# A change to a kernel

A Trainium2 kernel in raw Bass. Each change is traced through the code before it is run; then its result is given, and at the end why.

## The inputs

From the reference program:

~~~python
D_MODEL = 1024
BATCH = 1
SEQ = 256
DEPTH = 2
CTX_LEN = 256
GRID_W = 64
RMS_EPS = 1e-6
L2_EPS = 1e-6
ROPE_THETA = 10000.0
Q_BLOCK = 128
HEAD_DIM = 64
ATTN_SCALE = HEAD_DIM ** -0.5
DIFF_HEADS = 4
DIFF_V_DIM = 2 * HEAD_DIM
GQA_Q_HEADS = 8
GQA_KV_HEADS = 2
GQA_REP = GQA_Q_HEADS // GQA_KV_HEADS
DIFF_QK_W = DIFF_HEADS * 2 * HEAD_DIM
DIFF_V_W = DIFF_HEADS * DIFF_V_DIM
GQA_Q_W = GQA_Q_HEADS * HEAD_DIM
GQA_KV_W = GQA_KV_HEADS * HEAD_DIM
ATTN_SPLIT_IDX = (DIFF_QK_W, 2 * DIFF_QK_W, 2 * DIFF_QK_W + DIFF_V_W,
                  2 * DIFF_QK_W + DIFF_V_W + GQA_Q_W,
                  2 * DIFF_QK_W + DIFF_V_W + GQA_Q_W + GQA_KV_W)
ATTN_IN_W = 2 * DIFF_QK_W + DIFF_V_W + GQA_Q_W + 2 * GQA_KV_W
ATTN_OUT_W = DIFF_V_W + GQA_Q_W
GDN_HEADS = 8
GDN_HEAD_DIM = 128
GDN_W = GDN_HEADS * GDN_HEAD_DIM
GDN_CONV_K = 4
GDN_CONV_LEFT = 2
GDN_CHUNK = 64
GDN_IN_W = 4 * GDN_W + 4 * GDN_HEADS
FFN_HIDDEN = -(-8 * D_MODEL // (3 * 256)) * 256
~~~

The reference program's inputs, by name, type and shape:

~~~text
x: float32 [1, 256, 1024]
c: float32 [1, 1024]
ctx: float32 [1, 256, 1024]
c_ctx: float32 [1024]
ada_w: float32 [2, 1024, 6144]
ada_b: float32 [2, 6144]
norm_g: float32 [2, 4, 1024]
attn_w_in: float32 [1, 1024, 2304]
attn_w_out: float32 [1, 1024, 1024]
diff_lambda: float32 [1, 4, 64]
diff_subln_g: float32 [1, 128]
gqa_qk_g: float32 [1, 2, 64]
gdn_w_in: float32 [1, 1024, 4128]
gdn_conv_w: float32 [1, 4, 3072]
gdn_a_log: float32 [1, 2, 8]
gdn_dt_bias: float32 [1, 2, 8]
gdn_norm_g: float32 [1, 128]
gdn_w_out: float32 [1, 1024, 1024]
ffn_w_gate_up: float32 [2, 1024, 5632]
ffn_w_down: float32 [2, 2816, 1024]
~~~

## The kernel

This version passes the check below. Parts that the changes do not touch are left out, as marked.

~~~python
from contextlib import ExitStack
import numpy as np
import concourse.bass as bass
from concourse import mybir
F32 = mybir.dt.float32
F32R = mybir.dt.float32r
BF16 = mybir.dt.bfloat16
ALU = mybir.AluOpType
ACT = mybir.ActivationFunctionType
AXIS_X = mybir.AxisListType.X
P = 128
D = 1024
KT = D // P
CTX, LAT = 256, 256
T = CTX + LAT
STREAMS = ((0, CTX), (CTX, T))
GRID_W = 64
# ... lines 18 to 20 left out
HEAD = 64
DIFF_HEADS = 4
GQA_HEADS = 8
GQA_KV = 2
# ... lines 25 to 32 left out
BLOCK = 32
C_IDENT, C_ONES, C_TRIF, C_TRIB = 0, 128, 256, 384
C_HALF = 512
C_EPS = 514
C_ONE = 515
# ... lines 38 to 41 left out
C_N = 1288
R_NORM, R_C, R_SUB, R_GDN, R_QKG, R_N = 0, 64, 80, 81, 82, 84
def shape_tables():
# ... lines 45 to 55 left out
    rows, cols = (n // GRID_W).astype(np.float32), (n % GRID_W).astype(np.float32)
# ... lines 57 to 70 left out
ADA_WIDTH = 512
ADA_TILES = 2
ADA_STRIPS = 4
ADA_FIRST = 4
ADA_ROUNDS = KT // ADA_TILES
ADA_GROUPS = 6 * D // ADA_WIDTH
# ... lines 77 to 83 stand in the diff
GDN_STEPS = ([("ab", 0)] + [("k", h) for h in range(GH)]
             + [(kind, h) for h in range(GH) for kind in "vqz"])
CONV_TILES = [s for s in GDN_STEPS if s[0] in "kvq"]
CONV_CHANNEL = {"q": 0, "k": GH, "v": 2 * GH}
SCALED_BY_VECTOR = {"pre": (1, 4), "post": (1, 3, 6)}
DOWN_PARTS = ((0, 8), (8, 16), (16, FT))
def stat_at(n):
# ... lines 91 to 105 stand in the diff
    return step if d == 0 else (1, 0, 3, 2)[step]
def ada_after(phase, step):
    if phase == "start":
        return list(range(16))
# ... lines 110 to 117 stand in the diff
    before = [n // ADA_ROUNDS - 1] if n % ADA_ROUNDS == 0 and n and n - 1 not in flush else []
    return before, [n // ADA_ROUNDS] if n in flush else []
def stream():
    out = [("ada", n) for n in ada_after("start", 0)]
    for n, (kind, t) in enumerate(QKV_STEPS):
        out += [("qkv", kind, t)] + [("ada", a) for a in ada_after("qkv", n)]
    for n in range(len(ATT_UNITS)):
        out += [("ada", a) for a in ada_after("att", n)]
    out += [("attout", m) for m in range(KT)]
    for layer in range(2):
# ... lines 128 to 134 stand in the diff
def backbone(nc, x, c, ctx, c_ctx, ada_w, ada_b, norm_g, attn_w_in, attn_w_out, diff_lambda,
             diff_subln_g, gqa_qk_g, gdn_w_in, gdn_conv_w, gdn_a_log, gdn_dt_bias, gdn_norm_g,
             gdn_w_out, ffn_w_gate_up, ffn_w_down, tables, out):
    with ExitStack() as stack:
# ... lines 139 to 141 left out
        def at(name, shape, dtype, offset):
            return nc.alloc_sbuf_tensor_at(name, [P] + shape, dtype, offset=offset)[:]
# ... lines 144 to 148 left out
        N_RAW, N_SPLIT = 8, 3
# ... lines 150 to 159 left out
        BIG = top[0]
# ... lines 161 to 172 left out
        stats = place("stats", [4, 6])
# ... lines 174 to 176 left out
        tab = place("tab", [C_N])
# ... lines 178 to 182 left out
        ident, ones = tab[:, C_IDENT:C_IDENT + P], tab[:, C_ONES:C_ONES + P]
        block_ones, rotation = tab[:, C_BLOCK:C_BLOCK + P], tab[:, C_ROT:C_ROT + P]
        cosT, sinT = tab[:, C_COS:C_COS + LAT], tab[:, C_SIN:C_SIN + LAT]
        tri = [tab[:, C_TRIF:C_TRIF + P], tab[:, C_TRIB:C_TRIB + P]]
        eps, one = tab[:, C_EPS:C_EPS + 1], tab[:, C_ONE:C_ONE + 1]
        tok = at("tok", [4, D], F32, BIG)
        rowsA = at("rowsA", [P], F32, BIG + 16384)
        rowsB = at("rowsB", [P], F32, BIG + 16896)
# ... lines 191 to 201 stand in the diff
        qk_sq = at("qk_sq", [2, T], F32, BIG + 77824)
        qk_cosed = at("qk_cosed", [2, LAT], F32, BIG + 81920)
        qk_sined = at("qk_sined", [2, LAT], F32, BIG + 83968)
        v_fm = at("v_fm", [2, T], F32, BIG + 86016)
        s_tmp = at("s_tmp", [2, T], F32, scr)
        a_tmp = at("a_tmp", [2, T], F32, scr + 4096)
        k_fm = at("k_fm", [GH, T], F32, BIG)
        v_tok = at("v_tok", [GH, 4, P], F32, BIG + 16384)
        q_fm = at("q_fm", [GH, LAT], F32, BIG + 32768)
        z_fm = at("z_fm", [GH, LAT], F32, BIG + 40960)
# ... lines 212 to 231 left out
        read_squares = at("read_squares", [2, 2, LAT], F32, BIG + 16384)
        read_t = at("read_t", [2, 2, LAT], F32, BIG + 20480)
        read_rstd = at("read_rstd", [2, 2 * LAT], F32, BIG + 24576)
# ... lines 235 to 237 left out
        pre_rstd, pre_sq, _ = norm_views("pre", BIG + 73728)
        post_views = [norm_views("post0", BIG + 73728), norm_views("post1", H_BASE + 16384),
                      norm_views("post2", BIG + 73728), norm_views("post3", H_BASE + 16384)]
        y_views = [at("y0", [KT, T], F32, BIG), at("y1", [KT, T], F32, H_BASE),
# ... lines 242 to 249 stand in the diff
        products_done = sem("products_done")
        evacuated = [sem(f"evacuated{n}") for n in range(8)]
        raw_in = [sem(f"raw_in{n}") for n in range(N_RAW)]
        w_hi_ready, w_lo_ready = sem("w_hi_ready"), sem("w_lo_ready")
# ... lines 254 to 263 left out
        qk_normed, qk_cos, qk_roped, qk_out = sem("qk_normed"), sem("qk_cos"), sem("qk_roped"), sem("qk_out")
        max_ready, probs_ready, o_scaled = sem("max_ready"), sem("probs_ready"), sem("o_scaled")
# ... lines 266 to 286 left out
        if LAST_SUB < 2:
            chunks = [k for k in chunks if k[0] == "ada" or k[0] in ("qkv", "attout") or k[1] == 0]
        where = {key: n for n, key in enumerate(chunks)}
        split_chunks = [key for key in chunks if key[0] != "ada"]
        split_no = {key: n for n, key in enumerate(split_chunks)}
        def ahead(key, stop=None):
            last = len(split_chunks) - 1 if stop is None else split_no[stop]
            return min(split_no[key] + 2, last)
# ... lines 295 to 301 stand in the diff
            eng.wait_ge(raw_in[where[key] % N_RAW], landed[where[key]])
        def wait_product(eng, job):
            eng.wait_ge(products_done, done_at[job])
        def wait_evacuated(eng, job):
            bank, turn = turn_of[job]
            eng.wait_ge(evacuated[bank], turn)
        def release(ins, job):
            ins.then_inc(evacuated[turn_of[job][0]], 1)
        def bank(job):
            return banks[turn_of[job][0]]
# ... lines 312 to 324 left out
        def wait_scaled(eng, norm, i, k):
            on_vector = k in SCALED_BY_VECTOR[norm]
            tiles = scaled_tiles(norm, on_vector)
            eng.wait_ge(scaled[norm, on_vector], i * len(tiles) + tiles.index(k) + 1)
        def scale_pre(eng, i, k, on_vector):
# ... lines 330 to 332 left out
            (nc.vector if on_vector else nc.gpsimd).tensor_tensor(
                h_work[:, k, lo:T], xT[:, k, lo:T], pre_rstd[:, lo:T],
                ALU.mult).then_inc(scaled["pre", on_vector], 1)
        def scale_post(eng, i, k, on_vector):
# ... lines 337 to 339 left out
            (nc.vector if on_vector else nc.gpsimd).tensor_tensor(
                y_views[i][:, k, lo:T], y_views[i][:, k, lo:T], post_views[i][0][:, lo:T],
                ALU.mult).then_inc(scaled["post", on_vector], 1)
# ... lines 343 to 347 left out
        def units(ap):
            return ap.rearrange("p (u n) -> p u n", n=P)
# ... lines 350 to 399 left out
        def rows(block, count=1):
# ... lines 401 to 408 left out
        def core_jobs():
            jobs = [("kt", 0), ("kt", 1), ("vt", GH - 1), ("kt", 2), ("kt", 3), ("turn", 0)]
# ... lines 411 to 426 left out
        def gdn_tensor(pe, take, finish, project, to_tokens):
            def step(n):
# ... lines 429 to 433 left out
            def decays(bank_list):
                dsts = [take(("E",) + b, "extra") for b in bank_list]
# ... lines 436 to 487 left out
            FOUR = [(d, q) for q in range(2) for d in range(2)]
            def off_diagonal(half):
                jobs = [("Z32", d, half, q) for d, q in FOUR]
                dsts = [take(job, "core") for job in jobs]
# ... lines 492 to 499 left out
            def join_32(half):
                jobs = [("T32", d, half, q) for d, q in FOUR]
                dsts = [take(job, "core") for job in jobs]
# ... lines 503 to 516 left out
            def level_64(kind, c):
                dsts = [take((kind, d, c), "core") for d in range(2)]
# ... lines 519 to 531 left out
            for job in core_jobs():
# ... lines 533 to 573 left out
                elif kind in ("KS", "VN", "S", "O"):
# ... lines 575 to 585 left out
                    elif kind == "S":
# ... lines 587 to 590 left out
                        if s == 0:
                            wait_evacuated(pe, ("kt", GH - 1))
# ... lines 593 to 598 left out
                    for i in range(4):
                        part, h = dst[:, i * P:(i + 1) * P], 4 * hq + i
                        slot = d * GH + h
# ... lines 602 to 641 left out
        def gdn_scalar(act, link, split_to, rstd, preload_logs):
            act.wait_ge(pads_ready, 1)
            for n in range(LAST + 1):
# ... lines 645 to 676 left out
                if n == 1:
# ... lines 678 to 683 left out
                    nc.scalar.activation(gates[:, 2], gates[:, 2], ACT.Ln, bias=one).then_inc(gate_exp, 1)
# ... lines 685 to 713 left out
            for job in core_jobs():
# ... lines 715 to 751 left out
                elif kind == "VN":
                    s, d, hq = job[1:]
                    c = scan_chunk(d, s)
                    if s == 2 and (d, hq) == GROUPS[0]:
                        act.wait_ge(q_decayed, 4)
                        nc.scalar.activation(q_fm, q_fm, ACT.Square, scale=P * RMS_EPS ** 0.5).then_inc(q_squared, 1)
                        nc.scalar.activation(z_fm, z_fm, ACT.Copy, scale=colsA[:, R_GDN:R_GDN + 1]).then_inc(z_ready, 1)
# ... lines 759 to 763 left out
                    if s < CHUNKS - 1:
                        for i in range(4):
                            slot = d * GH + 4 * hq + i
# ... lines 767 to 770 left out
                    if s >= LAT_CHUNK:
                        for i in range(4):
                            slot = d * GH + 4 * hq + i
# ... lines 774 to 794 left out
        def gdn_vector(dve, link, split_to):
# ... lines 796 to 817 left out
            def solve_step(j):
# ... lines 819 to 823 left out
                ins = nc.vector.tensor_tensor(blocks[:, :, below, known], blocks[:, :, below, known], product, ALU.add)
# ... lines 825 to 834 left out
            def turn_scale(d):
                dve.wait_ge(inverse_in, d + 1)
                nc.vector.tensor_tensor(blocks[:, d], blocks[:, d],
                                        neg_d2b[d].unsqueeze(1 if d else 2).to_broadcast([P, BLOCK, BLOCK]),
                                        ALU.mult).then_inc(blocks_scaled, 1)
# ... lines 840 to 848 left out
            for n in range(LAST + 1):
# ... lines 850 to 860 left out
                if n == 2:
                    dve.wait_ge(gate_exp, 1)
                    link(nc.vector.tensor_tensor(gates[:, 1], gates[:, 1], gates[:, 2], ALU.add))
                    nc.vector.scalar_tensor_tensor(out=log_decay, in0=gates[:, 1], scalar=-1.0,
                                                   in1=alog_row.unsqueeze(1).to_broadcast([P, CHUNKS, 2 * GH]),
                                                   op0=ALU.mult, op1=ALU.mult).then_inc(gate_sp, 1)
                if n == 3:
# ... lines 868 to 875 left out
                    nc.vector.tensor_scalar(cum_both[:, :, :, 1, :], spread, -1.0, None, ALU.mult).then_inc(cum_ready, 1)
# ... lines 877 to 882 left out
                if u is not None:
# ... lines 884 to 887 left out
                    src = conv_in[u % 2][:, lo // CTX:2, :]
                    for j in (0, 1, 3):
                        ins = nc.vector.scalar_tensor_tensor(out=dst, in0=src[:, :, j:j + CTX], scalar=conv_tap(u, j),
# ... lines 891 to 906 left out
                if n == 16:
# ... lines 908 to 913 left out
                    nc.vector.tensor_tensor(end_scale, d2, wl, ALU.mult).then_inc(unit_gates, 1)
# ... lines 915 to 922 left out
            for job in core_jobs():
# ... lines 924 to 926 left out
                elif kind == "T32":
                    half = job[1]
                    for d, q in [(d, q) for q in range(2) for d in range(2)]:
                        one_bank = ("T32", d, half, q)
                        b = 2 * q + d
                        src = bank(one_bank).rearrange("p (u n) -> p u n", n=BLOCK)
# ... lines 933 to 971 left out
                elif kind == "S":
# ... lines 973 to 977 left out
                    else:
                        dve.wait_ge(state_decayed, decayed_at[s, d, hq])
                        ins = nc.vector.tensor_tensor(state[:, slots, :], units(bank(job)), state[:, slots, :], ALU.add)
                    release(ins, job)
                elif kind == "O":
# ... lines 983 to 987 left out
                    else:
                        wait_evacuated(dve, ("O", s - 1, 1 - d, hq))
                        ins = nc.vector.tensor_tensor(dst, dst, units(bank(job)), ALU.add)
# ... lines 991 to 995 left out
        def read_out(dve, link, pair):
# ... lines 997 to 1002 left out
            nc.vector.tensor_tensor(t, o_heads(pair), read_rstd[:, pair % 2].rearrange("p (h n) -> p h n", h=2),
                                    ALU.mult).then_inc(read32, 1)
# ... lines 1005 to 1008 left out
        def gdn_gpsimd(pool, link, split_o):
# ... lines 1010 to 1032 left out
            def decay_queries(d):
                for hq in range(2):
                    for c in range(LAT_CHUNK, CHUNKS):
                        wait_evacuated(pool, ("RL", c, d, hq))
                    nc.gpsimd.tensor_tensor(q_dec[d][hq], q_dec[d][hq], q_fm[:, 4 * hq:4 * hq + 4, :],
                                            ALU.mult).then_inc(q_decayed, 1)
# ... lines 1039 to 1060 left out
            for s, d, hq in decayed_list:
# ... lines 1062 to 1066 left out
                nc.gpsimd.tensor_tensor(state[:, slots, :], state[:, slots, :], by, ALU.mult).then_inc(state_decayed, 1)
            pool.wait_ge(z_ready, 1)
            for pair in range(READS):
# ... lines 1070 to 1072 left out
                nc.gpsimd.tensor_tensor(o_heads(pair), o_heads(pair), z_fm[:, 2 * pair:2 * pair + 2, :],
                                        ALU.mult).then_inc(gated, 1)
# ... lines 1075 to 1081 left out
        def _(pe):
            jobs = [0]
            def finish(ins, job):
                jobs[0] += 1
                done_at[job] = jobs[0]
                ins.then_inc(products_done, 1)
            def take(job, ring="work"):
                b = RINGS[ring][taken[ring] % len(RINGS[ring])]
                taken[ring] += 1
                if used[b]:
                    pe.wait_ge(evacuated[b], used[b])
                used[b] += 1
                turn_of[job] = (b, used[b])
# ... lines 1095 to 1101 stand in the diff
                finish(m, ("mod", group))
            def ada(ids):
                for n in ids:
                    if n == 0:
                        pe.wait_ge(silu_ready, 1)
                        pe.wait_ge(ada_cleared, 1)
                    before, after = ada_turns(n)
                    for group in before:
                        turn_rows(group)
                    wait_raw(pe, ("ada", n))
                    w = raw_slot(("ada", n)).rearrange("p (t a) m -> p t (a m)", t=ADA_TILES)
                    for t in range(ADA_TILES):
                        k = n % ADA_ROUNDS * ADA_TILES + t
                        strip = 32 * (k % ADA_STRIPS)
                        m = nc.tensor.matmul(banks[0][strip:strip + 2, :], silu_c[:, k, :], w[:, t, :],
                                             start=(k < ADA_STRIPS), stop=(k >= KT - ADA_STRIPS))
                    finish(m, ("ada", n))
                    for group in after:
                        turn_rows(group)
# ... lines 1121 to 1129 left out
            def weights(key):
# ... lines 1131 to 1133 left out
                slot = (w_hi[n % N_SPLIT], w_lo[where[key] % N_RAW])
# ... lines 1135 to 1159 left out
            def post_norm(i):
# ... lines 1161 to 1163 left out
                finish(nc.tensor.matmul(dst[:, lo:T], ones, post_views[i][2][:, lo:T],
# ... lines 1165 to 1169 left out
                        pe.wait_ge(o_lo_ready, base)
                    project((name, m), ("y", i, m), first_out(i))
            def ffn(layer):
                i = 2 * layer + 1
# ... lines 1174 to 1179 stand in the diff
                        w = weights(("down", layer, m, part))
                        def hidden_there(k):
                            pe.wait_ge(act_hi_ready, layer * FT + k + 1)
                            pe.wait_ge(act_lo_ready, layer * FT + k + 1)
# ... lines 1184 to 1186 left out
                        finish(last, ("down", layer, m, part))
                    done_at[("y", i, m)] = jobs[0]
# ... lines 1189 to 1203 left out
            for n in range(len(QKV_STEPS) + 2):
# ... lines 1205 to 1208 left out
                if 0 < n <= len(QKV_STEPS) and QKV_STEPS[n - 1] in V_TILES:
                    step = QKV_STEPS[n - 1]
                    wait_evacuated(pe, ("qkv",) + step)
                    to_tokens(("v_turned",) + step, v_fm[:, V_TILES.index(step) % 2, :])
                for u in stat_at(n):
                    wait_evacuated(pe, ("qkv",) + QK_TILES[u])
                    finish(nc.tensor.matmul(take(("qk_stat", u), "side"), block_ones, qk_sq[:, u % 2, :],
                                            start=True, stop=True), ("qk_stat", u))
                for u in rotate_at(n):
                    if u in NORMED:
                        pe.wait_ge(qk_normed, NORMED.index(u) + 1)
                    else:
                        wait_evacuated(pe, ("qkv",) + QK_TILES[u])
                    dst = take(("rot", u))
# ... lines 1223 to 1258 stand in the diff
                    ada(ada_after("att", n))
                if 2 <= n < len(ATT_UNITS) + 2:
                    turn(n - 2)
                if 3 <= n < len(ATT_UNITS) + 3:
                    values(n - 3)
                if n in SUBLN_AT:
                    h = SUBLN_AT.index(n)
                    wait_evacuated(pe, ("o", h))
                    finish(nc.tensor.matmul(take(("o_stat", h)), ones, o_sq, start=True, stop=True),
# ... lines 1268 to 1290 left out
        def _(act):
            chain = [0]
            splits = [0]
            def link(ins):
                chain[0] += 1
                ins.then_inc(act_chain, 1)
                act.wait_ge(act_chain, chain[0])
            def split_to(n):
                while splits[0] <= n:
# ... lines 1300 to 1304 left out
                    tiles, w = chunk_shape(key)
                    nc.scalar.activation(w_hi[m % N_SPLIT][:, 0:tiles, 0:w], raw_slot(key)[:, 0:tiles, 0:w],
                                         ACT.Copy).then_inc(w_hi_ready, 1)
# ... lines 1308 to 1351 left out
            def ffn(layer):
                i = 2 * layer + 1
                lo = first_token(i)
                for n in range(2 * FT):
# ... lines 1356 to 1358 left out
                    if n % 2 == 0:
                        wait_product(act, key)
                        if n >= 4:
                            wait_evacuated(act, ("gate", layer, n - 3))
                        release(nc.scalar.activation(s_tmp[:, j % 2, lo:T], bank(key)[:, lo:T], ACT.Silu), key)
                    else:
                        wait_evacuated(act, key)
                        nc.scalar.activation(act_hi[:, n // 2, lo:T], a_tmp[:, j % 2, lo:T],
                                             ACT.Copy).then_inc(act_hi_ready, 1)
# ... lines 1368 to 1386 left out
            for dst, src in row_dmas:
                act.dma_start(dst, src).then_inc(rows_in, 16)
# ... lines 1389 to 1395 left out
            for n in range(len(QKV_STEPS) + 2):
                if n < len(QKV_STEPS):
                    key = ("qkv",) + QKV_STEPS[n]
                    split_to(ahead(key, LAST_QKV))
                    if QKV_STEPS[n] in QK_TILES:
                        u = QK_TILES.index(QKV_STEPS[n])
                        wait_product(act, key)
                        if u >= 3:
                            act.wait_ge(qk_out, u - 2)
# ... lines 1405 to 1409 left out
                    else:
# ... lines 1411 to 1414 left out
                        release(nc.scalar.activation(v_fm[:, v % 2, :], bank(key), ACT.Copy), key)
                for u in stat_at(n):
                    rstd(qk_sq[:, u % 2, :], bank(("qk_stat", u)), ("qk_stat", u), 1.0 / HEAD)
            for n in range(len(ATT_UNITS) + 4):
# ... lines 1419 to 1456 stand in the diff
            out_project(0, "attout")
            post_norm(0)
            pre_norm(1)
# ... lines 1460 to 1470 left out
        def _(dve):
            chain = [0]
            splits = [0]
            def link(ins):
                chain[0] += 1
                ins.then_inc(dve_chain, 1)
                dve.wait_ge(dve_chain, chain[0])
            def split_to(n):
                while splits[0] <= n:
                    m = splits[0]
                    key = split_chunks[m]
                    tiles, w = chunk_shape(key)
# ... lines 1483 to 1487 left out
            def take_mods(group):
                layer, g = divmod(group, ADA_GROUPS)
                part, half = divmod(g, 2)
                job, tiles = ("mod", group), ADA_WIDTH // P
# ... lines 1492 to 1497 left out
                if part % 3 and half:
# ... lines 1499 to 1502 left out
                    nc.vector.scalar_tensor_tensor(out=dst, in0=dst, scalar=float(part % 3 == 1), in1=gain,
                                                   op0=ALU.add, op1=ALU.mult).then_inc(mods_ready, 1)
            def ada(ids):
                for n in ids:
                    before, after = ada_turns(n)
                    for group in before:
                        take_mods(group)
                    if n % ADA_ROUNDS == ADA_ROUNDS - 1:
                        wait_product(dve, ("ada", n))
                        if n >= ADA_ROUNDS:
                            wait_product(dve, ("mod", n // ADA_ROUNDS - 1))
                        nc.vector.tensor_copy(ada_rows, banks[0]).then_inc(rows_ready, 1)
                    for group in after:
                        take_mods(group)
# ... lines 1517 to 1549 left out
            def ffn(layer):
                i = 2 * layer + 1
                lo = first_token(i)
                for n in range(2 * FT):
                    split_to(ahead(("gate", layer, n)))
                    if n % 2:
                        j = layer * FT + n // 2
                        key = ("gate", layer, n)
                        wait_product(dve, key)
                        wait_evacuated(dve, ("gate", layer, n - 1))
                        if n >= 5:
# ... lines 1561 to 1566 stand in the diff
            nc.vector.memset(banks[0], 0.0).then_inc(ada_cleared, 1)
            for n, (cols, count) in enumerate(((colsA, R_N), (ada_bias, 2 * 6 * KT), (conv_cols, 4 * 3 * GH))):
                wait_product(dve, ("cols", n))
                release(nc.vector.tensor_copy(cols[:, 0:count], bank(("cols", n))[:, 0:count]), ("cols", n))
            lam_pairs = lam_row.rearrange("p (a b d) -> p a b d", a=2, b=2)
            link(nc.vector.tensor_tensor(lam_pairs[:, :, 0, :], lam_pairs[:, :, 0, :], lam_pairs[:, :, 1, :],
                                         ALU.mult))
# ... lines 1574 to 1577 left out
            nc.vector.tensor_scalar(sub_gain, colsA[:, R_SUB:R_SUB + 1], 1.0 - LAM_INIT, None,
                                    ALU.mult).then_inc(lam_ready, 1)
# ... lines 1580 to 1585 left out
            for n in range(len(QKV_STEPS) + 2):
                if n < len(QKV_STEPS):
                    kind, t = QKV_STEPS[n]
                    split_to(ahead(("qkv", kind, t), LAST_QKV))
                    ada(ada_after("qkv", n))
                if 0 < n <= len(QKV_STEPS) and QKV_STEPS[n - 1] in V_TILES:
                    kind, t = QKV_STEPS[n - 1]
# ... lines 1593 to 1605 stand in the diff
                    nc.vector.scalar_tensor_tensor(out=qk_n[:, u % 3, :], in0=qk_n[:, u % 3, :], scalar=gain,
                                                   in1=qk_sq[:, u % 2, :], op0=ALU.mult,
                                                   op1=ALU.mult).then_inc(qk_normed, 1)
                for u in rotate_at(n):
# ... lines 1610 to 1612 left out
                    release(nc.vector.tensor_tensor(qk_sined[:, u % 2, :], bank(("rot", u))[:, 0:LAT], sinT,
                                                    ALU.mult), ("rot", u))
                    wait_evacuated(dve, ("rot", u))
                    dve.wait_ge(qk_cos, u + 1)
# ... lines 1617 to 1637 stand in the diff
                    dve.wait_ge(lam_ready, 1)
                link(nc.vector.tensor_tensor(stats[:, n % 4, 5:6], stats[:, n % 4, 5:6], lam_two[:, 4:5], ALU.mult))
                nc.vector.scalar_tensor_tensor(out=p[:, 0, :], in0=p[:, 1, :], scalar=stats[:, n % 4, 5:6],
                                               in1=p[:, 0, :], op0=ALU.mult, op1=ALU.add).then_inc(probs_ready, 1)
            def split_o(tile):
                nc.vector.tensor_copy(h_hi[:, tile, :], o_sb[:, tile, :]).then_inc(o_hi_ready, 1)
            for n in range(len(ATT_UNITS) + 4):
                if n < len(ATT_UNITS):
                    maxima(n)
                    ada(ada_after("att", n))
                if 1 <= n < len(ATT_UNITS) + 1:
                    normalize(n - 1)
# ... lines 1650 to 1660 stand in the diff
                    nc.vector.scalar_tensor_tensor(out=o_sb[:, h, :], in0=o_sb[:, h, :], scalar=sub_gain,
                                                   in1=o_sq, op0=ALU.mult, op1=ALU.mult).then_inc(o_scaled, 1)
                    dve.wait_ge(o_scaled, h + 1)
                    split_o(h)
            for m in range(KT):
                split_to(ahead(("attout", m)))
# ... lines 1667 to 1687 left out
        def _(pool):
            chain = [0]
            def link(ins):
                chain[0] += 1
                ins.then_inc(pool_chain, 1)
                pool.wait_ge(pool_chain, chain[0])
# ... lines 1694 to 1708 left out
            def split_o(tile, src, lo):
                nc.gpsimd.tensor_tensor(h_lo[:, tile, lo:T], src, h_hi[:, tile, lo:T].bitcast(F32),
                                        ALU.subtract).then_inc(o_lo_ready, 1)
            pre_norm(0)
            for n in range(len(QKV_STEPS) + 2):
                for u in rotate_at(n):
                    if u in NORMED:
                        pool.wait_ge(qk_normed, NORMED.index(u) + 1)
                    else:
                        wait_evacuated(pool, ("qkv",) + QK_TILES[u])
                    if u >= 2:
                        pool.wait_ge(qk_roped, u - 1)
                    nc.gpsimd.tensor_tensor(qk_cosed[:, u % 2, :], qk_n[:, u % 3, CTX:T], cosT,
                                            ALU.mult).then_inc(qk_cos, 1)
                    pool.wait_ge(qk_roped, u + 1)
# ... lines 1724 to 1733 stand in the diff
                split_o(tile, o_sb[:, tile, :], 0)
            post_norm(0)
            pre_norm(1)
            ffn(0)
            post_norm(1)
            if LAST_SUB == 3:
                pre_norm(2)
                gdn_gpsimd(pool, link, split_o)
# ... lines 1742 to 1746 left out
        def _(sp):
            def columns(w, lo, width=P):
                return w[:, lo:lo + width].rearrange("(k p) m -> p k m", p=P)
            def source(key):
                kind = key[0]
                if kind == "ada":
                    layer, n = divmod(key[1], ADA_GROUPS * ADA_ROUNDS)
                    group, part = divmod(n, ADA_ROUNDS)
                    rows = slice(part * ADA_TILES * P, (part + 1) * ADA_TILES * P)
                    return columns(ada_w[layer][rows, :], group * ADA_WIDTH, ADA_WIDTH)
# ... lines 1757 to 1764 stand in the diff
                if kind == "down":
                    a, b = DOWN_PARTS[key[3]]
                    return columns(ffn_w_down[key[1]][a * P:b * P, :], key[2] * P)
                if kind == "gdn":
                    col = {"q": 0, "k": GW, "v": 2 * GW, "z": 3 * GW, "ab": 4 * GW}[key[1]]
                    return columns(gdn_w_in[0], col + key[2] * P, chunk_shape(key)[1])
                return columns(gdn_w_out[0], key[1] * P)
            vec = lambda a, n: a.rearrange("(r p) -> r p", p=P)
            sp.dma_start(tab, tables).then_inc(tables_in, 16)
            sp.dma_start(tok[:, 0:2, :], ctx[0].rearrange("(t p) d -> p t d", p=P)).then_inc(tok_in, 16)
            sp.dma_start(tok[:, 2:4, :], x[0].rearrange("(t p) d -> p t d", p=P)).then_inc(tok_in, 16)
            for n, key in enumerate(chunks):
                if n >= N_RAW:
                    last = chunks[n - N_RAW]
                    wait_product(sp, split_job(last))
                if key[0] == "gdnout":
                    if n % N_RAW == Z_SLOT:
                        wait_product(sp, ("T32", 1, 1, 1))
                    elif n % N_RAW in (INVERSE_SLOT, INVERSE_SLOT + 1):
                        wait_product(sp, ("Z64", 1, CHUNKS - 1))
                    elif n % N_RAW in (TURNED_SLOT, TURNED_SLOT + 1):
                        wait_product(sp, ("T64", 1, CHUNKS - 1))
                    elif n % N_RAW in (Q_DEC_SLOT, Q_DEC_SLOT + 1):
                        wait_product(sp, ("O", CHUNKS - 1, 1, 1))
                slot, done = w_raw[n % N_RAW], raw_in[n % N_RAW]
                if key[:2] == ("qkv", "gq"):
                    for g in range(GQA_KV):
# ... lines 1792 to 1797 stand in the diff
                    sp.dma_start(dst[:, 0:src.shape[1], 0:src.shape[2]], src).then_inc(done, 16)
            for t in range(LAT // P):
                for half in range(2):
                    wait_evacuated(sp, ("out", t, half))
                sp.dma_start(out[0, t * P:(t + 1) * P, :], out_sb[:, t, :]).then_inc(out_stored, 16)
            sp.wait_ge(out_stored, 16 * (LAT // P))
ROW_DMAS = 12
# ... lines 1805 to 1810 stand in the diff
    if key[0] in ("ada", "gate", "down", "qkv", "gdn"):
        return key
    return ("y", 0 if key[0] == "attout" else 2, key[1])
_INS = ['x', 'c', 'ctx', 'c_ctx', 'ada_w', 'ada_b', 'norm_g', 'attn_w_in', 'attn_w_out', 'diff_lambda',
        'diff_subln_g', 'gqa_qk_g', 'gdn_w_in', 'gdn_conv_w', 'gdn_a_log', 'gdn_dt_bias', 'gdn_norm_g',
        'gdn_w_out', 'ffn_w_gate_up', 'ffn_w_down']
def kernel(**inputs):
# ... lines 1818 to 1824 left out
    for name, a in given + [("tables", shape_tables())]:
        arrays[f"in_{name}"] = a
        args.append(nc.dram_tensor(f"in_{name}", a.shape, _mybir.dt.from_np(a.dtype), kind="ExternalInput").ap())
    args.append(nc.dram_tensor("out_0", (1, LAT, D), F32, kind="ExternalOutput").ap())
# ... lines 1829 to 1831 left out
~~~

## The check

Each version is built for the chip and then run in the instruction-level simulator with its race detector on. The run must end, and the outputs must be finite and agree with the reference within bounds. A version can fail by a data race, a semaphore race, a deadlock, NaN or inf, wrong values, a read of memory that it has not written, or a refusal by the build. The simulator fills memory that was never written with NaN and refuses most reads of bytes that still belong to an earlier tile.

## Change 1, to the kernel above

~~~diff
--- before.py
+++ after.py
@@ -77,7 +77,7 @@
 ADA_N = 2 * ADA_GROUPS * ADA_ROUNDS
 QKV_STEPS = ([("gk", 0), ("gv", 0)] + [("dk", t) for t in range(4)] + [("dv", t) for t in range(4)]
              + [("dq", t) for t in range(4)] + [("gq", t) for t in range(4)])
-ATT_UNITS = [(head, qb) for head in range(DIFF_HEADS + GQA_HEADS) for qb in range(T // P)]
+ATT_UNITS = [(tile, qb) for tile in range(KT) for qb in range(T // P)]
 QK_TILES = [s for s in QKV_STEPS if s[0] not in ("gv", "dv")]
 V_TILES = [s for s in QKV_STEPS if s[0] in ("gv", "dv")]
 NORMED = [u for u, s in enumerate(QK_TILES) if s[0] in ("gk", "gq")]
@@ -91,15 +91,10 @@
     return [u for u in NORMED if QKV_STEPS.index(QK_TILES[u]) == n - 1]
 def rotate_at(n):
     return [u for u, s in enumerate(QK_TILES) if QKV_STEPS.index(s) == n - (2 if u in NORMED else 1)]
-ATT_PAIR = {n: n - n // 3 - 1 for n in range(len(ATT_UNITS)) if n % 3}
-def maps_of(head):
-    if head < DIFF_HEADS:
-        return [(head, 0, 1 + head), (head, 1, 1 + head)]
-    g, r = divmod(head - DIFF_HEADS, GQA_HEADS // GQA_KV)
-    return [(DIFF_HEADS + r, g, 0)]
-def map_no(n, m):
-    pairs = min(n, DIFF_HEADS * 4)
-    return n + pairs + m
+def key_tile(tile):
+    return 1 + tile if tile < DIFF_HEADS else 0
+def turned_maps(tile):
+    return range(1 if tile < DIFF_HEADS else 2)
 def keys_of(qb):
     return T if qb >= CTX // P else CTX
 def scan_chunk(d, step):
@@ -110,8 +105,10 @@
     pair = lambda base, m: [base + 2 * m, base + 2 * m + 1]
     if phase == "qkv" and step % 2:
         return pair(16, step // 2)
-    if phase == "att" and step % 3 and ATT_PAIR[step] < 31:
-        return pair(34, ATT_PAIR[step])
+    if phase == "att" and step % 4:
+        return pair(34, step - step // 4 - 1)
+    if phase == "gate0" and step % 2 and step < 14:
+        return pair(82, step // 2)
     return []
 def ada_turns(n):
     flush = (ada_after("start", 0)[-1], ADA_N - 1)
@@ -128,7 +125,7 @@
         if layer:
             out += [("gdn", kind, t) for kind, t in GDN_STEPS] + [("gdnout", m) for m in range(KT)]
         for n in range(2 * FT):
-            out += [("gate", layer, n)]
+            out += [("gate", layer, n)] + [("ada", a) for a in ada_after(f"gate{layer}", n)]
         for m in range(KT):
             out += [("down", layer, m, part) for part in range(3)]
     return out
@@ -191,11 +188,11 @@
         rowsC = at("rowsC", [P], F32, BIG + 17408)
         act_hi = at("act_hi", [FT, T], F32R, BIG)
         act_lo = at("act_lo", [FT, T], F32R, BIG + FT * T * 4)
-        q_sb = at("q_sb", [KT, 2, T], F32, BIG)
+        q_sb = at("q_sb", [KT, T], F32, BIG)
         k_sb = at("k_sb", [5, T], F32, BIG + 32768)
-        v_sb = at("v_sb", [4, 768], F32, BIG + 43008)
+        v_sb = at("v_sb", [4, 640], F32, BIG + 43008)
         probs = at("probs", [3, 2, T], F32, BIG + 55296)
-        probsT = at("probsT", [2, 4, P], F32, BIG + 67584)
+        probsT = at("probsT", [2, 2, 4, P], F32, BIG + 16384)
         o_sb = at("o_sb", [KT, T], F32, BIG + 71680)
         o_sq = at("o_sq", [T], F32, BIG + 88064)
         qk_n = at("qk_n", [3, T], F32, BIG + 71680)
@@ -242,8 +239,8 @@
                    at("y2", [KT, T], F32, BIG), at("y3", [KT, T], F32, H_BASE)]
         out_sb = at("out_sb", [2, D], F32, BIG)
         banks = [stack.enter_context(nc.psum_tensor(f"bank{n}", [P, T], F32))[:] for n in range(8)]
-        RINGS = {"work": (2, 3, 4, 5, 6), "side": (7, 1), "extra": (0, 7, 1), "core": (2, 3, 4, 5, 6, 7, 1, 0)}
-        taken = {"work": 0, "side": 0, "extra": 0, "core": 0}
+        RINGS = {"work": (2, 3, 4, 5, 6), "side": (7, 1), "att": (2, 3, 4, 5, 6, 1), "out": (7,), "extra": (0, 7, 1), "core": (2, 3, 4, 5, 6, 7, 1, 0)}
+        taken = {ring: 0 for ring in RINGS}
         used = [0] * 8
         turn_of = {}
         done_at = {}
@@ -295,7 +292,7 @@
         FIRST_CHUNK = [("qkv", "gk", 0), ("gate", 0, 0), ("gdn", "ab", 0), ("gate", 1, 0)]
         landed = []
         for n, key in enumerate(chunks):
-            landed.append((landed[n - N_RAW] if n >= N_RAW else 0) + 16 * (2 if key[:2] == ("qkv", "gq") else 1))
+            landed.append((landed[n - N_RAW] if n >= N_RAW else 0) + 16 * (2 if key[:2] == ("qkv", "gq") else 3 if key[0] == "attout" else 1))
         def raw_slot(key):
             return w_raw[where[key] % N_RAW]
         def wait_raw(eng, key):
@@ -1095,7 +1092,7 @@
                 return banks[b]
             def turn_rows(group):
                 pe.wait_ge(rows_ready, group + 1)
-                dst = take(("mod", group))
+                dst = take(("mod", group), "att" if group in ATT_GROUPS else "work")
                 for k in range(ADA_WIDTH // P):
                     m = nc.tensor.matmul(dst[:, 2 * k:2 * k + 2], ada_rows[:, k * P:(k + 1) * P],
                                          tab[:, C_FOLD:C_FOLD + 2], start=True, stop=True)
@@ -1174,6 +1171,7 @@
                 lo = first_token(i)
                 for n in range(2 * FT):
                     project(("gate", layer, n), ("gate", layer, n), lo, i if n == 0 else None)
+                    ada(ada_after(f"gate{layer}", n))
                 for m in range(KT):
                     dst = take(("y", i, m))[:, lo:T]
                     for part, (a, b) in enumerate(DOWN_PARTS):
@@ -1223,36 +1221,46 @@
                     finish(nc.tensor.matmul(dst[:, 0:LAT], rotation, qk_n[:, u % 3, CTX:T],
                                             start=True, stop=True), ("rot", u))
             def scores(n):
-                head, qb = ATT_UNITS[n]
-                for m, (qt, half, kt) in enumerate(maps_of(head)):
-                    if qb == 0:
-                        pe.wait_ge(qk_out, 5 + qt + 1)
-                    dst = take(("s", n, m))
-                    finish(nc.tensor.matmul(dst[:, 0:keys_of(qb)], q_sb[:, qt, half, qb * P:(qb + 1) * P],
-                                            k_sb[:, kt, 0:keys_of(qb)], start=True, stop=True), ("s", n, m))
+                tile, qb = ATT_UNITS[n]
+                if qb == 0:
+                    pe.wait_ge(qk_out, 5 + tile + 1)
+                dsts = [take(("s", n, m), "att") for m in range(2)]
+                for m in range(2):
+                    half = slice(m * HEAD, (m + 1) * HEAD)
+                    finish(nc.tensor.matmul(dsts[m][:, 0:keys_of(qb)], q_sb[half, tile, qb * P:(qb + 1) * P],
+                                            k_sb[half, key_tile(tile), 0:keys_of(qb)], start=True, stop=True),
+                           ("s", n, m))
             def turn(n):
-                qb = ATT_UNITS[n][1]
+                tile, qb = ATT_UNITS[n]
                 pe.wait_ge(probs_ready, n + 1)
-                dst = take(("t", n))
-                for t in range(keys_of(qb) // P):
-                    m = nc.tensor.transpose(dst[:, t * P:(t + 1) * P],
-                                            probs[:, n % 3, 0, t * P:(t + 1) * P], ident)
-                finish(m, ("t", n))
+                for m in turned_maps(tile):
+                    dst = take(("t", n, m), "att")
+                    for t in range(keys_of(qb) // P):
+                        last = nc.tensor.transpose(dst[:, t * P:(t + 1) * P],
+                                                   probs[:, n % 3, m, t * P:(t + 1) * P], ident)
+                    finish(last, ("t", n, m))
             def values(n):
-                head, qb = ATT_UNITS[n]
+                tile, qb = ATT_UNITS[n]
                 if n == 0:
                     wait_evacuated(pe, ("v_turned", "dv", 3))
                 if qb == 0:
-                    take(("o", head), "side")
-                dst = bank(("o", head))
-                wait_evacuated(pe, ("t", n))
-                c0 = head * P if head < DIFF_HEADS else 512 + (head - DIFF_HEADS) // 4 * P
+                    take(("o", tile), "out")
+                dst = bank(("o", tile))
+                for m in turned_maps(tile):
+                    wait_evacuated(pe, ("t", n, m))
                 tiles = keys_of(qb) // P
                 for t in range(tiles):
-                    m = nc.tensor.matmul(dst[:, qb * P:(qb + 1) * P], v_sb[:, t, c0:c0 + P],
-                                         probsT[:, n % 2, t, :], start=(t == 0), stop=(t == tiles - 1))
-                finish(m, ("v", n))
-                done_at[("o", head)] = jobs[0]
+                    if tile < DIFF_HEADS:
+                        last = nc.tensor.matmul(dst[:, qb * P:(qb + 1) * P], v_sb[:, t, tile * P:(tile + 1) * P],
+                                                probsT[:, n % 2, 0, t, :], start=(t == 0), stop=(t == tiles - 1))
+                        continue
+                    for m in range(2):
+                        c0 = DIFF_HEADS * P + m * HEAD
+                        last = nc.tensor.matmul(dst[m * HEAD:(m + 1) * HEAD, qb * P:(qb + 1) * P],
+                                                v_sb[:, t, c0:c0 + HEAD], probsT[:, n % 2, m, t, :],
+                                                start=(t == 0), stop=(t == tiles - 1))
+                finish(last, ("v", n))
+                done_at[("o", tile)] = jobs[0]
             for n in range(len(ATT_UNITS) + 4):
                 if n < len(ATT_UNITS):
                     scores(n)
@@ -1419,38 +1427,35 @@
                 if n == SPLIT_OUT_AT:
                     split_to(ahead(("attout", 0)))
                 if n < len(ATT_UNITS):
-                    head, qb = ATT_UNITS[n]
-                    for m in range(len(maps_of(head))):
-                        act.wait_ge(max_ready, map_no(n, m) + 1)
+                    tile, qb = ATT_UNITS[n]
+                    for m in range(2):
+                        act.wait_ge(max_ready, 2 * n + m + 1)
                         if n >= 3:
-                            wait_product(act, ("t", n - 3))
+                            wait_product(act, ("t", n - 3, turned_maps(ATT_UNITS[n - 3][0])[-1]))
                         release(nc.scalar.activation(probs[:, n % 3, m, 0:keys_of(qb)],
                                                      bank(("s", n, m))[:, 0:keys_of(qb)], ACT.Exp,
                                                      bias=stats[:, n % 4, m:m + 1],
                                                      accum_out=stats[:, n % 4, 2 + m:3 + m]), ("s", n, m))
                 if 3 <= n < len(ATT_UNITS) + 3 and ATT_UNITS[n - 3][1] == 3:
-                    head = ATT_UNITS[n - 3][0]
-                    src = bank(("o", head))
-                    wait_product(act, ("o", head))
-                    if head == 0:
+                    tile = ATT_UNITS[n - 3][0]
+                    src = bank(("o", tile))
+                    wait_product(act, ("o", tile))
+                    if tile == 0:
                         act.wait_ge(qk_out, len(QK_TILES))
-                    if head < DIFF_HEADS:
-                        if head:
-                            act.wait_ge(o_scaled, head)
+                    if tile < DIFF_HEADS:
+                        if tile:
+                            act.wait_ge(o_scaled, tile)
                         nc.scalar.activation(o_sq, src, ACT.Square)
-                        release(nc.scalar.activation(o_sb[:, head, :], src, ACT.Copy), ("o", head))
-                    else:
-                        tile, half = divmod(head - DIFF_HEADS, 2)
-                        rows = slice(half * HEAD, (half + 1) * HEAD)
-                        release(nc.scalar.activation(o_sb[rows, DIFF_HEADS + tile, :], src[rows, :], ACT.Copy),
-                                ("o", head))
+                    release(nc.scalar.activation(o_sb[:, tile, :], src, ACT.Copy), ("o", tile))
                 if 2 <= n < len(ATT_UNITS) + 2:
-                    keys = keys_of(ATT_UNITS[n - 2][1])
-                    wait_product(act, ("t", n - 2))
-                    if n >= 4:
-                        wait_product(act, ("v", n - 4))
-                    release(nc.scalar.activation(probsT[:, (n - 2) % 2, 0:keys // P, :],
-                                                 units(bank(("t", n - 2))[:, 0:keys]), ACT.Copy), ("t", n - 2))
+                    tile, qb = ATT_UNITS[n - 2]
+                    for m in turned_maps(tile):
+                        job = ("t", n - 2, m)
+                        wait_product(act, job)
+                        if n >= 4:
+                            wait_product(act, ("v", n - 4))
+                        release(nc.scalar.activation(probsT[:, (n - 2) % 2, m, 0:keys_of(qb) // P, :],
+                                                     units(bank(job)[:, 0:keys_of(qb)]), ACT.Copy), job)
                 if n in SUBLN_AT:
                     h = SUBLN_AT.index(n)
                     rstd(o_sq, bank(("o_stat", h)), ("o_stat", h), 1.0 / P)
@@ -1561,6 +1566,7 @@
                             dve.wait_ge(act_lo_ready, j - 1)
                         release(nc.vector.tensor_tensor(a_tmp[:, j % 2, lo:T], bank(key)[:, lo:T],
                                                         s_tmp[:, j % 2, lo:T], ALU.mult), key)
+                    ada(ada_after(f"gate{layer}", n))
                 for m in range(KT):
                     split_to(ahead(("down", layer, m, 2)))
                     sum_y(i, m)
@@ -1593,13 +1599,8 @@
                     job = ("v_turned", kind, t)
                     wait_product(dve, job)
                     src = units(bank(job))
-                    if kind == "dv":
-                        release(nc.vector.tensor_copy(v_sb[:, :, t * P:(t + 1) * P], src), job)
-                    else:
-                        dst = v_sb[:, :, 512:768].rearrange("p t (g r d) -> p t g r d", g=GQA_KV, r=2)
-                        src = src.rearrange("p t (g d) -> p t g d", g=GQA_KV)
-                        nc.vector.tensor_copy(dst[:, :, :, 0, :], src)
-                        release(nc.vector.tensor_copy(dst[:, :, :, 1, :], src), job)
+                    t = t if kind == "dv" else DIFF_HEADS
+                    release(nc.vector.tensor_copy(v_sb[:, :, t * P:(t + 1) * P], src), job)
                 for u in stat_at(n):
                     wait_evacuated(dve, ("qk_stat", u))
                     gain = colsA[:, R_QKG + (0 if QK_TILES[u][0] == "gq" else 1):][:, 0:1]
@@ -1617,21 +1618,21 @@
                     nc.vector.tensor_tensor(qk_n[:, u % 3, CTX:T], qk_cosed[:, u % 2, :], qk_sined[:, u % 2, :],
                                             ALU.add).then_inc(qk_roped, 1)
             def maxima(n):
-                head, qb = ATT_UNITS[n]
-                for m in range(len(maps_of(head))):
+                qb = ATT_UNITS[n][1]
+                for m in range(2):
                     wait_product(dve, ("s", n, m))
                     nc.vector.tensor_reduce(stats[:, n % 4, m:m + 1], bank(("s", n, m))[:, 0:keys_of(qb)], AXIS_X,
                                             ALU.max, negate=True).then_inc(max_ready, 1)
             def normalize(n):
-                head, qb = ATT_UNITS[n]
-                maps = len(maps_of(head))
+                tile, qb = ATT_UNITS[n]
                 p = probs[:, n % 3, :, 0:keys_of(qb)]
-                for m in range(maps):
+                for m in range(2):
                     wait_evacuated(dve, ("s", n, m))
-                link(nc.vector.reciprocal(stats[:, n % 4, 4:4 + maps], stats[:, n % 4, 2:2 + maps]))
+                link(nc.vector.reciprocal(stats[:, n % 4, 4:6], stats[:, n % 4, 2:4]))
                 first = nc.vector.tensor_scalar(p[:, 0, :], p[:, 0, :], stats[:, n % 4, 4:5], None, ALU.mult)
-                if maps == 1:
-                    first.then_inc(probs_ready, 1)
+                if tile >= DIFF_HEADS:
+                    nc.vector.tensor_scalar(p[:, 1, :], p[:, 1, :], stats[:, n % 4, 5:6], None,
+                                            ALU.mult).then_inc(probs_ready, 1)
                     return
                 link(first)
                 if n == 0:
@@ -1650,11 +1651,10 @@
                 if n == SPLIT_OUT_AT:
                     split_to(ahead(("attout", 0)))
                 if 3 <= n < len(ATT_UNITS) + 3 and ATT_UNITS[n - 3][1] == 3:
-                    head = ATT_UNITS[n - 3][0]
-                    if head >= DIFF_HEADS and head % 2:
-                        wait_evacuated(dve, ("o", head - 1))
-                        wait_evacuated(dve, ("o", head))
-                        split_o(DIFF_HEADS + (head - DIFF_HEADS) // 2)
+                    tile = ATT_UNITS[n - 3][0]
+                    if tile >= DIFF_HEADS:
+                        wait_evacuated(dve, ("o", tile))
+                        split_o(tile)
                 if n in SUBLN_AT:
                     h = SUBLN_AT.index(n)
                     wait_evacuated(dve, ("o_stat", h))
@@ -1724,10 +1724,8 @@
                     if u < 5:
                         last = nc.gpsimd.tensor_copy(k_sb[:, u, :], qk_n[:, u % 3, :])
                     else:
-                        for half in range(2):
-                            last = nc.gpsimd.tensor_scalar(q_sb[:, u - 5, half, :], qk_n[:, u % 3, :],
-                                                           tab[:, C_HALF + half:C_HALF + half + 1], one,
-                                                           ALU.mult, ALU.mult)
+                        last = nc.gpsimd.tensor_scalar(q_sb[:, u - 5, :], qk_n[:, u % 3, :], HEAD ** -0.5, None,
+                                                       ALU.mult)
                     last.then_inc(qk_out, 1)
             for tile in range(KT):
                 pool.wait_ge(o_hi_ready, tile + 1)
@@ -1757,8 +1755,6 @@
                 if kind == "qkv":
                     col = {"gk": GK_COL, "gv": GV_COL, "dk": DK_COL, "dv": DV_COL, "dq": DQ_COL}
                     return columns(attn_w_in[0], col[key[1]] + key[2] * P)
-                if kind == "attout":
-                    return columns(attn_w_out[0], key[1] * P)
                 if kind == "gate":
                     j, up = divmod(key[2], 2)
                     return columns(ffn_w_gate_up[key[1]], up * FFN + j * P)
@@ -1792,6 +1788,14 @@
                         col = GQ_COL + g * (GQA_HEADS // GQA_KV) * HEAD + key[2] * HEAD
                         sp.dma_start(slot[:, :, g * HEAD:(g + 1) * HEAD],
                                      columns(attn_w_in[0], col, HEAD)).then_inc(done, 16)
+                elif key[0] == "attout":
+                    rest = attn_w_out[0][DIFF_HEADS * P:, key[1] * P:(key[1] + 1) * P]
+                    sp.dma_start(slot[:, 0:DIFF_HEADS, :],
+                                 columns(attn_w_out[0][0:DIFF_HEADS * P, :], key[1] * P)).then_inc(done, 16)
+                    for g in range(GQA_KV):
+                        src = rest[g * (KT - DIFF_HEADS) * HEAD:(g + 1) * (KT - DIFF_HEADS) * HEAD, :]
+                        sp.dma_start(slot[g * HEAD:(g + 1) * HEAD, DIFF_HEADS:KT, :],
+                                     src.rearrange("(r d) m -> d r m", d=HEAD)).then_inc(done, 16)
                 else:
                     src = source(key)
                     dst = slot.rearrange("p (t a) m -> p t (a m)", t=ADA_TILES) if key[0] == "ada" else slot
@@ -1805,6 +1809,7 @@
 TURNED_SLOT, INVERSE_SLOT, Q_DEC_SLOT, Z_SLOT = 0, 2, 5, 7
 LAST_SUB = 3
 LAST_QKV = ("qkv",) + QKV_STEPS[-1]
+ATT_GROUPS = range(8, 20)
 SPLIT_OUT_AT = len(ATT_UNITS) - 4
 SUBLN_AT = [4 * h + 7 for h in range(DIFF_HEADS)]
 def split_job(key):
~~~

### Trace

1. Hunks in order.
 - `ATT_UNITS`: 12 heads x 4 blocks (48) becomes 8 tiles x 4 (32).
 - `key_tile` and `turned_maps` replace `maps_of` and `map_no`.
 - `ada_after`: new "att" rule and a new "gate0" phase; `stream()` adds ada chunks after gates.
 - `q_sb` is halved, `v_sb` is 640 wide, `probsT` is [2,2,4,P] at BIG+16384.
 - Rings "att" (2,3,4,5,6,1) and "out" (7,) are added.
 - `landed`: 3 DMAs for attout.
 - `turn_rows` uses "att" for `ATT_GROUPS`.
 - PE and DVE `ffn` call `ada`.
 - PE `scores`, `turn`, `values`: 64-row halves, two maps, output halves.
 - ACT exp, `o` evacuation and `probsT` copy follow tiles.
 - DVE: gv copy, `maxima`, `normalize`, `split_o` by tile.
 - Pool: q scaled by `HEAD ** -0.5`.
 - SP: attout in three DMAs. `ATT_GROUPS = range(8, 20)`; `SPLIT_OUT_AT` keeps its formula.

2. Ada coverage. Start gives 0..15. Qkv odd steps 1..17 give 16..33. Att: 24 steps with `step % 4`, so 34..81. Gate0 odd steps 1..13 give 82..95. Total 96 = 2*12*4. In att the `before` groups run from n=36 (group 8) to n=80 (group 19), matching `range(8, 20)`. The chunk total before gdn is unchanged, so slot constants such as `Z_SLOT` keep their phase.

3. Addresses. `q_sb` is 8*512*4 = 16384 bytes, ending where `probsT` begins; `probsT` is 8192 bytes, ending at 24576, below `k_sb` at 32768. `v_sb` ends at 53248, below `probs` at 55296. Does `probsT` overwrite `rowsA`..`rowsC` (16384 to 17920) too early? ACT writes it after `wait_product(act, job)` for a transpose that PE issues long after the row products. MATMULs complete in program order on PE, so the earlier row reads are over. Closed.

4. Scores operands. `q_sb[half, ...]` and `k_sb[half, ...]` both start at partition 0 or 64. Do the two row tiles share a bank? `dsts = [take(...), take(...)]` takes consecutive "att" entries, which are different banks. The PSUM page of the Trainium skill forbids only different row tiles in one bank × quadrant. Closed.

5. Values. GQA writes partitions 0..63 and 64..127 of bank 7, interleaved over t, each with start at t==0. The PSUM page confines a clear to the quadrants written, so the halves do not clear each other. A later qb's start clears bits, not the finished columns' data. Bank 7 is retaken at iteration 4t+3 after ACT's release at 4t+2. Closed.

6. Values of the result. A gq tile r holds head r in the lower half and head 4+r in the upper; `k_sb[:,0]` and `v_sb` columns 512+64m match those halves. Attout rows `rest[g*256:(g+1)*256]` with `(r d) m -> d r m` land at `slot[g*64+d, 4+r]`, the same order as `o_sb`. Three DMAs of 16 agree with `landed`'s 48. The arithmetic holds.

7. Softmax counters. `max_ready` rises twice per unit and is awaited as 2n+m+1. For GQA only the second DVE multiply increments `probs_ready`; DVE is FIFO and its next op starts after the pipe drains, so the first multiply has ended. The `probs` slot is reused after the last turned map of unit n-3. `o_hi_ready` order is tiles 0..3 at n=7,11,15,19, then tile 4 at n=22, as Pool expects. Closed.

8. Raw slots around `SPLIT_OUT_AT`. It is now 32-4 = 28. At that iteration ACT runs `split_to(ahead(("attout", 0)))` before its exps, and `ahead` reaches attout 2. Which chunk must be consumed before attout 2 can load? With ada 81 at position A-1, attout 2 is A+2, and SP waits for `chunks[A-6]`, which is ada 76: `wait_product(sp, split_job(last))`. Attout 0 and 1 need ada 74 and 75.

9. When does PE run ada 76? Pair index is step - step//4 - 1. Step 27 gives 20, so 74 and 75. Step 28 has none. Step 29 gives 21, so 76 and 77. Hence ACT at iteration 28 needs a product from PE iteration 29. In the old text the split came at 44, attout 2 needed ada 90, and pair 28 ran at step 43, so it had already been issued.

10. Can PE reach ada 76 while ACT stands at the top of iteration 28? "att" takes from iteration 27 on: s27_0, s27_1, t25_0, t25_1 (ada 74 is not a multiple of 4, so no mod), s28_0, s28_1, t26_0, t26_1, s29_0, s29_1. With six banks, s29_0 and s29_1 reuse the banks of t25_0 and t25_1, released by ACT in iteration 27. Turn(26) needs DVE's normalize(26) in iteration 27; values(25) needs t25 released. So `scores(29)` is issued.

11. Then `ada([76, 77])`: 76 % 4 == 0 and 75 is not in `flush`, so `turn_rows(18)` comes before the matmuls. `rows_ready` 19 was raised by DVE at ada 75 in iteration 27. Next, `take(("mod", 18), "att")`: six takes back is s28_0. `pe.wait_ge(evacuated[b], used[b])` therefore needs the release of s28_0, done only by ACT's Exp of unit 28. "work" takes do not alter this: the last `o_stat` was at n=19.

12. The cycle: ACT waits inside `split_to` for attout 2 before Exp 28. SP has not started that DMA, as it waits for product ada 76. PE waits for Exp 28's release before ada 76. The raw wait of ACT's split lies in left-out lines 1300 to 1304, but the printed activation reads `raw_slot(key)`, whose new bytes cannot exist before that DMA. DVE cannot help: its own split comes after normalize(27) and it never releases s28_0.

13. Gate0 ada, briefly. Four chunks per two gates mean gate n+2 needs gate n-2 done, and bank 0 is recopied before `turn_rows`. No second cycle appears there. Placement of `ada_rows` is left out.

14. Weighing. Layout, halves and weight order agree; the cycle of step 12 is met at attention iteration 28 and does not depend on timing, since each wait is on a fixed queue position. The forecast is a hang.

Verdict before the run: it deadlocks (chance of passing: 4 in 100).

### Result

The version deadlocked.

~~~text
DeadlockException: Deadlock detected!
simulate(): machine quiescent with 54 timeline(s) still parked — deadlock:
  core 0 I-10945: parked on SemWait { wait: SyncWait { sync_type: semaphore, id: 117, ant_name: Some("w_hi_ready"), wait_mode: sem_ge_imm, wait_value: Some(21), wait_reg: None }, receive_overhead_ns: 7 }
  core 0 I-12492: parked on SemWait { wait: SyncWait { sync_type: semaphore, id: 148, ant_name: Some("o_hi_ready"), wait_mode: sem_ge_imm, wait_value: Some(7), wait_reg: None }, receive_overhead_ns: 35 }
[cut]
~~~

## Trying a fix

Steps 8 to 12 found it. `w_hi_ready` 21 is 18 QKV splits plus attout 0 to 2; `o_hi_ready` 7 is Pool's wait for tile 6. `SPLIT_OUT_AT` must follow PE step 29, which issues ada 76; step 30 restores the old one-step margin.

~~~diff
--- before.py
+++ after.py
@@ -1811,5 +1811,5 @@
 LAST_QKV = ("qkv",) + QKV_STEPS[-1]
 ATT_GROUPS = range(8, 20)
-SPLIT_OUT_AT = len(ATT_UNITS) - 4
+SPLIT_OUT_AT = len(ATT_UNITS) - 2
 SUBLN_AT = [4 * h + 7 for h in range(DIFF_HEADS)]
 def split_job(key):
~~~

At iteration 30 ACT has run Exp 28 and Exp 29, so the bank of s28_0 is free for mod 18 and PE can finish ada 76 without the split. DVE takes mod 18 at 29, before its own split. The later att takes wait only on earlier iterations. The main risk is what the deadlock hid: ada work now runs beside gate0, and the placement of `ada_rows` and `silu_c` is left out. Chance of passing: 77 in 100.

The patched version passed the check.

The run confirms that the split at 30 breaks the cycle and that the gate0 ada work passes behind it in the simulator; the patched version was not run on a chip. The patch cures the fault by placing the split two iterations later. "Must follow PE step 29" is too strong: at iteration 29 Exp 28 is already queued ahead. Reading `w_hi_ready` 21 as a split's wait rests on left-out lines.

## Why change 1 failed

The rule comes from the code: a wait must not depend on work queued behind it on the engine that waits. The old kernel was protected by its numbers: it split at 44, and its attout 2 needed ada 90, issued at step 43. `SPLIT_OUT_AT` kept its formula while the ada schedule under it moved. A chip would hang as well, since these are plain semaphore waits in in-order queues (not run).

The trace in hindsight. The forecast was right. Steps 8 to 12 decided it, and their numbers recount.

Step 7 is false where it says "its next op starts after the pipe drains, so the first multiply has ended". The VectorE page of the Trainium skill says that the DRAIN is not a data-visibility fence and that an instruction that is not held starts earlier. The patched version keeps that pair of multiplies, and the simulator accepts it.

Step 4's "forbids only" is too narrow: the PSUM page also bars two engines from one bank and quadrant at once.

Step 12 inferred ACT's raw wait from left-out lines; the message agrees with it. The pass of the patched version settles the doubt over gate0 in step 13 for the simulator only.

To carry over. When a schedule changes around a prefetch point, recompute which queued product the prefetch's slot reuse needs, and check that nothing on the way to that product, directly or through another engine, needs work queued after the prefetch's wait on the waiting engine, such as the release of a bank.
